# A change to a kernel

A Trainium2 kernel in raw Bass. Each change is traced through the code before it is run; then its result is given, and at the end why.

## The inputs

From the reference program:

~~~python
D_MODEL = 2048
BATCH = 1
SEQ = 256
DEPTH = 1
DEC_BATCH = 8
DEC_SEQ = 4
PAST_LEN = 1024
PAGE_SIZE = 128
HEAD_DIM = 64
D_MIX = D_MODEL
D_ATT = D_MIX // 4
D_SSD = D_MIX // 2
D_LRU = D_MIX - D_ATT - D_SSD
H_ATT = D_ATT // HEAD_DIM
H_SSD = D_SSD // HEAD_DIM
SSD_GROUPS = 2
SSD_STATE = 128
SSD_CHUNK = 128
CONV_W = 4
SSD_CONV_DIM = D_SSD + 2 * SSD_GROUPS * SSD_STATE
LRU_BLOCKS = D_LRU // HEAD_DIM
LRU_BW = D_LRU // LRU_BLOCKS
LRU_C = 8.0
D_FF = ((8 * D_MODEL // 3 + 127) // 128) * 128
Q_BLOCK = 128
RMS_EPS = 1e-6
IN_SIZES = (D_ATT, D_ATT, D_ATT, H_ATT, D_SSD, SSD_CONV_DIM, H_SSD, D_LRU, D_LRU)
N_IN = sum(IN_SIZES)
kernel_name = "hymba_fox_ssd_rglru_macaron_step"
F32 = jnp.float32
~~~

The reference program's inputs, by name, type and shape:

~~~text
x_prompt: float32 [1, 256, 2048]
x_sample: float32 [8, 4, 2048]
cache_k: float32 [1, 80, 128, 8, 64]
cache_v: float32 [1, 80, 128, 8, 64]
cache_logf: float32 [1, 80, 128, 8]
page_table: int32 [8, 8]
state_ssd: float32 [1, 8, 16, 64, 128]
state_ssd_conv: float32 [1, 8, 3, 1536]
state_lru: float32 [1, 8, 512]
state_lru_conv: float32 [1, 8, 3, 512]
ffn1_norm: float32 [1, 2048]
ffn1_w_gate: float32 [1, 2048, 5504]
ffn1_w_up: float32 [1, 2048, 5504]
ffn1_w_down: float32 [1, 5504, 2048]
mix_norm: float32 [1, 2048]
w_in: float32 [1, 2048, 5144]
fox_b_f: float32 [1, 8]
ssd_conv_w: float32 [1, 4, 1536]
ssd_conv_b: float32 [1, 1536]
ssd_dt_bias: float32 [1, 16]
ssd_a_log: float32 [1, 16]
ssd_d: float32 [1, 16]
ssd_norm: float32 [1, 1024]
lru_conv_w: float32 [1, 4, 512]
lru_conv_b: float32 [1, 512]
lru_w_a: float32 [1, 8, 64, 64]
lru_b_a: float32 [1, 512]
lru_w_x: float32 [1, 8, 64, 64]
lru_b_x: float32 [1, 512]
lru_lambda: float32 [1, 512]
w_out: float32 [1, 2048, 2048]
ffn2_norm: float32 [1, 2048]
ffn2_w_gate: float32 [1, 2048, 5504]
ffn2_w_up: float32 [1, 2048, 5504]
ffn2_w_down: float32 [1, 5504, 2048]
final_norm: float32 [2048]
~~~

## The kernel

This version passes the check below. Parts that the changes do not touch are left out, as marked.

~~~python
from contextlib import ExitStack
import numpy as np
import concourse.bass as bass
from concourse import mybir
F32 = mybir.dt.float32
F32R = mybir.dt.float32r
I32 = mybir.dt.int32
ACT = mybir.ActivationFunctionType
ALU = mybir.AluOpType
AX = mybir.AxisListType
P = 128
D = 2048
KT = D // P
NP_, ND, NT = 256, 8, 4
NS = ND * NT
N = NP_ + NS
DFF = 5504
FT = DFF // P
GROUPS = (15, 15, 13)
HG = max(GROUPS)
EPS = 1e-6
H_ATT, H_SSD, HD, ST = 8, 16, 64, 128
PAGE, PAGES = 128, 8
PAST = PAGE * PAGES
POOLP = 80
VRING = 4
SEGW = 3 * P + NS
CW = 4
HC = CW - 1
XBC, DSSD, DLRU = 1536, 1024, 512
XT_, LT_ = XBC // P, DLRU // P
LRU_C = 8.0
O_Q, O_K, O_V, O_F, O_Z = 0, 512, 1024, 1536, 1544
O_XBC, O_DT, O_G, O_U = 2568, 4104, 4120, 4632
BIG = 1.0e30
MIX = 1
IN_TILES, OUT_TILES = 41, 32
LOADS = 4
R_CW, R_CB, R_LW, R_LB, R_BA, R_BX, R_LAM, R_NRM = 0, 48, 60, 76, 80, 84, 88, 92
NPAR = 100
AT = {}
class Plan:
    def __init__(self, nc, at, end):
        self.nc, self.at, self.end = nc, at, end
    def __call__(self, name, shape, dtype=F32):
        size = 4 * int(np.prod(shape[1:]))
        t = self.nc.alloc_sbuf_tensor_at(name, list(shape), dtype, offset=self.at)
        AT[name] = self.at
        self.at += -(-size // 32) * 32
        assert self.at <= self.end, (name, self.at, self.end)
        return t
def build(nc, I, O):
    ctx = ExitStack()
    sems = {}
    def sem(name):
        if name not in sems:
            sems[name] = ctx.enter_context(nc.semaphore(name))
        return sems[name]
# ... lines 59 to 65 left out
    ident = fixed("ident", [P, P])
    ones = fixed("ones", [P, P])
# ... lines 68 to 75 left out
    sq = fixed("sq", [P, 2, N])
    ssum = fixed("ssum", [P, N])
    rs = fixed("rs", [P, 3, N])
    XAT = fixed.at
    xT = fixed("xT", [P, KT, N])
    ARENA = fixed.at
# ... lines 82 to 134 left out
    LATE = mix.at
# ... lines 136 to 165 left out
    def over(other, name, shape, dtype=F32):
        return Plan(nc, AT[other], SB1)(name, shape, dtype)
# ... lines 168 to 179 left out
    yT = Plan(nc, AT["xn_hi"], AT["xn_lo"])("yT", [P, KT, N])
    ynat = fin("ynat", [P, 3, D])
    bank = [ctx.enter_context(nc.psum_tensor(f"bank{i}", [P, 512], F32)) for i in range(8)]
    STAT = 7
# ... lines 184 to 193 left out
    XA0 = {(f, g): (f * 3 + g) * KT + f * MIX * OUT_TILES for f in range(2) for g in range(3)}
    XO0 = 3 * KT
    NORM = {"ffn1": (0, 0, 0), "mix": (1, XO0, 1), "ffn2": (1 + MIX, XA0[1, 0], 2), "final": (2 + MIX, XA0[1, 2] + KT, 3)}
    FN = [NORM["ffn1"][0], NORM["ffn2"][0]]
    def cols(w, k0, nk, c0, width=P):
        rows = w.rearrange("(k p) c -> p k c", p=P)
        return rows[:, k0:k0 + nk, bass.ds(c0, width)]
    def tile_ap(buf, slot, nk):
        return buf[:, slot, 0:nk * P]
    WG = [I["ffn1_w_gate"][0], I["ffn2_w_gate"][0]]
    WU = [I["ffn1_w_up"][0], I["ffn2_w_up"][0]]
    WD = [I["ffn1_w_down"][0], I["ffn2_w_down"][0]]
    IN0, OUT0 = seg["in"], seg["out"]
    T_Q, T_K, T_V, T_X, T_U, T_G, T_Z = 1, 5, 9, 13, 25, 29, 33
    IN_COL = [O_F] + [o + P * j for o, c in ((O_Q, 4), (O_K, 4), (O_V, 4), (O_XBC, 12), (O_U, 4), (O_G, 4), (O_Z, 8))
                      for j in range(c)]
    x_save = nc.dram_tensor("x_save", [P, KT, N], F32, kind="Internal").ap()
    suf_d = nc.dram_tensor("suf_d", [ND, H_ATT, PAST], F32, kind="Internal").ap()
    SC, CS, WDC = 0, 1, 2
    SR = slice(32, 48)
    SQ = [slice(NS * r, NS * (r + 1)) for r in range(4)]
    def sampled(ap):
        return ap.rearrange("p (b t) -> p b t", t=NT)
    def strided(ap, at, *dims):
        return bass.AP(ap.tensor, ap.offset + at, [list(ap.ap[0])] + [list(d) for d in dims])
    def windows(ap, at):
        return strided(ap, at, (HC + NT, ND), (1, NT))
    STEPS = [("in", 0), ("in", 1), ("in", 2), ("gates", 0), ("in", 3), ("gates", 1), ("in", 4), ("gates", 2), ("in", 5)]
# ... lines 222 to 224 left out
    def tile():
        return [("in", next(tiles))]
# ... lines 227 to 236 left out
    def ssd(n):
        return [("ssd", next(heads)) for _ in range(n)]
# ... lines 239 to 243 left out
    def out(n=1):
        return [("out", next(outs)) for _ in range(n)]
# ... lines 246 to 256 left out
    JOB = {}
# ... lines 258 to 276 left out
    def page_of(u):
        return (u // 32 * 4 + u % 4) * PAGES + u % 32 // 4
    def key_slot(r):
        return kts[:, r, :] if r < 2 else kvn[:, r - 2, 0:512]
    def value_slot(u):
        w = u - 32
        if w < 0:
            return u % VRING, u // VRING + 1
        slot = w % (2 * VRING)
        return slot, w // (2 * VRING) + 1 + (32 // VRING if slot < VRING else 0)
    def in_bank(t):
        return bank[t % 2 if t else 4]
    def side(*name):
        return bank[5 + JOB[name] % 3]
    def claim(pe, *name):
        j = JOB[name]
        if j >= 3:
            pe.wait_ge(sem(f"side_read{j % 3}"), j // 3)
        return side(*name)
    def side_done(*name):
        return sem(f"side_done{JOB[name] % 3}")
    def side_read(*name):
        return sem(f"side_read{JOB[name] % 3}")
    def take(eng, *name):
        eng.wait_ge(side_done(*name), JOB[name] // 3 + 1)
        return side(*name)
    def copied(eng, *name):
        eng.wait_ge(side_read(*name), JOB[name] // 3 + 1)
    def h0_of(name, u):
        t = I[name] if name in I else O[name]
        return t[0, 4 * (u % 2):4 * (u % 2) + 4, u // 2 * 2:u // 2 * 2 + 2].rearrange("b e p n -> (e p) b n")
    def masked_b(g, half):
        return bexp[:, 2 * g + half, 1536:2048].rearrange("p (b n) -> p b n", b=4)
    UP1 = seg["up", 1, 0]
    HALF = KT * P // 2
    def half_of(buf, slot, late):
        return buf[:, slot, late * HALF:(late + 1) * HALF]
    def copies(ap, n):
        return ap.unsqueeze(1).to_broadcast([ap.shape[0], n, ap.shape[1]])
    def seg_slot(h):
        return mseg[:, h % 3, :] if h % 3 < 2 else mseg3[:]
    def spread(ap, n):
        return ap.unsqueeze(2).to_broadcast([ap.shape[0], ap.shape[1], n])
    def back(ap):
        step, n = ap.ap[-1]
        return bass.AP(ap.tensor, ap.offset + step * (n - 1), [list(d) for d in ap.ap[:-1]] + [[-step, n]])
    def rows_of(blk):
        return P if blk < 2 else NS
    def toks(blk):
        return slice(blk * P, blk * P + rows_of(blk))
    PAIRS = ((slice(0, NP_), 0, slice(0, NP_)), (slice(NP_, 3 * P), 1, slice(P, NP_)),
# ... lines 328 to 330 left out
    def _(sp):
# ... lines 332 to 334 left out
        def load(base, it4, j, src, nk):
            i = base + j + it4
            if not isinstance(i, int) or i >= LOADS:
                sp.wait_ge(sem("lo_done"), i - LOADS + 1)
            elif i == 1:
                sp.wait_ge(sem("x_loaded1"), 16)
            elif i:
                sp.wait_ge(sem(f"raw_ready{i - 1}"), 16)
            slot = (base + j) % LOADS
            sp.dma_start(tile_ap(wraw, slot, nk).rearrange("p (k c) -> p k c", k=nk), src)\
                .then_inc(sem(f"raw_ready{slot}"), 16)
        for f in range(2):
# ... lines 347 to 362 left out
            if f == 0 and MIX:
# ... lines 364 to 371 left out
                def load_out(part, it4, j):
                    slot = (OUT0 + j) % LOADS
                    sp.wait_ge(sem("lo_done"), it4 + (OUT0 + part * KT + j - LOADS + 1))
                    for a, q in enumerate(((0, 3), (1, 2))[part]):
                        sp.dma_start(wraw[:, slot, a * 512:(a + 1) * 512].rearrange("p (k c) -> p k c", k=4),
                                     wo[:, q, :, bass.ds(it4 * P + j * P, P)])\
                            .then_inc(sem(f"wo_half{slot}" if a else f"raw_ready{slot}"), 16)
                def load_mix(n):
                    if n < IN_TILES:
                        load(IN0, 0, n, cols(win, 0, KT, IN_COL[n], P), KT)
                    else:
                        n -= IN_TILES
                        load_out(n // KT, 0, n % KT)
                def load_page(buf, slot, name, u):
                    at = page_of(u)
                    page = sp.value_load(pid[0:1, at:at + 1], min_val=0, max_val=POOLP - 1)
                    sp.dma_start(buf[:, slot, :],
                                 I[name][0].rearrange("n s h d -> (n s) (h d)")[bass.ds(page * PAGE, PAGE), :])\
                        .then_inc(sem(f"{name}_loaded{slot}"), 16)
                def value_page_free(u):
                    w = u - 32
                    if 4 <= w < 8:
                        sp.wait_ge(sem("scores_read"), 2)
                    elif w >= 8:
                        sp.wait_ge(sem("vpage_used"), u - 2 * VRING + 1)
                    elif u >= VRING:
                        sp.wait_ge(sem("vpage_used"), u - VRING + 1)
                def load_h0(u):
                    sp.dma_start(h0[:, u % 4, :].rearrange("q (j n) -> q j n", j=4), h0_of("state_ssd", u))\
                        .then_inc(sem(f"h0_loaded{u % 4}"), 16)
                AHEAD = LOADS - 1
# ... lines 403 to 435 left out
                    elif what == "merge":
                        sp.wait_ge(sem("lo_done"), IN0 + IN_TILES)
                        for u in range(4):
                            load_h0(u)
                    elif what == "unit" and i:
                        u = i - 1
                        copied(sp, "up", u)
                        sp.dma_start(h0_of("ssd_state_sample", u), snew[:, u % 2, :].rearrange("q (j n) -> q j n", j=4))\
                            .then_inc(sem(f"snew_stored{u % 2}"), 16)
                        if u + 4 < 2 * ND:
                            load_h0(u + 4)
                load_mix(IN_TILES + KT + AHEAD)
                with sp.Fori(1, KT // 4) as it:
                    for j in range(4):
                        load_out(1, it * 4, j)
        sp.wait_ge(sem("y_ready"), 6)
        sp.wait_ge(sem("y_ready2"), 6)
        for r in range(2):
            sp.dma_start(O["y_prompt"][0, r * P:(r + 1) * P, :], ynat[:, r, :]).then_inc(sem("stored"), 16)
        sp.dma_start(O["y_sample"].rearrange("b t d -> (b t) d"), ynat[0:NS, 2, :]).then_inc(sem("stored"), 16)
        sp.wait_ge(sem("stored"), 48)
        sp.wait_ge(sem("kv_stored"), 16 * 7)
        for q in range(2):
            sp.wait_ge(sem(f"hist_stored{q}"), 64)
            sp.wait_ge(sem(f"snew_stored{q}"), 16 * ND)
        sp.wait_ge(sem("lru_stored"), 16 * 2)
        sp.wait_ge(sem("state_stored"), 16 * 2)
    @block.gpsimd
    def _(pool):
        pool.memset(ident[:], 0.0).then_inc(sem("ident_zero"), 1)
        pool.memset(ones[:], 1.0).then_inc(sem("const_ready"), 1)
        pool.wait_ge(sem("ident_zero"), 1)
        pool.affine_select(out=ident[:], in_=ident[:], compare_op=ALU.not_equal, fill=1.0, base=0,
                           pattern=[[-1, P]], channel_multiplier=1).then_inc(sem("const_ready"), 1)
        pool.memset(tri[:], 1.0).then_inc(sem("pool_fill"), 1)
        pool.memset(tris[0:NS, :], 1.0).then_inc(sem("pool_fill"), 1)
# ... lines 472 to 505 left out
        for e in range(2):
# ... lines 507 to 510 left out
            for w, name in ((lwa, "lru_w_a"), (lwx, "lru_w_x")):
                pool.dma_start(w[half, :, half], I[name][0].rearrange("(c e) i j -> e i c j", e=2)[e])\
                    .then_inc(sem("small_loaded"), 16)
        def sum_square(n, k):
            pool.wait_ge(sem("squared"), n * KT + k + 1)
            if isinstance(k, int) and k == 0:
                if n:
                    pool.wait_ge(sem("stat_ready"), n)
                pool.tensor_copy(ssum[:], sq[:, 0, :]).then_inc(sem("summed"), 1)
            else:
                raise AssertionError
        def sum_rest(n, k, odd):
            pool.wait_ge(sem("squared"), n * KT + k + 1)
            pool.wait_ge(sem("summed"), n * KT + k)
            pool.tensor_tensor(ssum[:], ssum[:], sq[:, odd, :], ALU.add).then_inc(sem("summed"), 1)
        def sums(n):
            sum_square(n, 0)
            sum_rest(n, 1, 1)
            with pool.Fori(1, KT // 2) as it:
                sum_rest(n, it * 2, 0)
                sum_rest(n, it * 2 + 1, 1)
# ... lines 532 to 566 left out
        KO, VO = [O["k_prompt"][0, 0], O["k_sample"][0]], [O["v_prompt"][0, 0], O["v_sample"][0]]
        for step in STEPS:
# ... lines 569 to 574 left out
            elif what == "turn_gates":
                pool.wait_ge(sem("nat_ready"), 1)
                for b in range(2):
                    pool.dma_start(O["logf_prompt"][0, 0, toks(b), :], lfo[:, b, :]).then_inc(sem("kv_stored"), 16)
                pool.dma_start(O["logf_sample"][0].rearrange("b t h -> (b t) h"), lfo[0:NS, 2, :]).then_inc(sem("kv_stored"), 16)
            elif what == "turn_kv":
# ... lines 581 to 627 left out
            elif what == "state":
                copied(pool, "state", i)
                pool.dma_start(O["ssd_state_prompt"][0, 0, 8 * i:8 * i + 8].rearrange("(j e) p n -> (e p) j n", e=2),
                               sst[:, i, :].rearrange("q (j n) -> q j n", j=4)).then_inc(sem("state_stored"), 16)
            elif what == "ssd" and 1 <= i <= H_SSD:
                h = i - 1
                pool.wait_ge(sem("lseg_exp"), h + 1)
                if h == 0:
                    copied(pool, "cb", 1)
                if h >= 3:
                    take(pool, "y", (h - 3) // 2)
                for n, cs in ((P, slice(0, 3 * P)), (NS, slice(3 * P, SEGW))):
                    m = pool.tensor_tensor(seg_slot(h)[0:n, cs], lseg[0:n, h % 2, cs], cbm[0:n, h // 8, cs], ALU.mult)
                m.then_inc(sem("mseg_ready"), 1)
        sums(2)
        sums(3)
    @block.tensor
    def _(pe):
        pe.wait_ge(sem("const_ready"), 2)
        for b in range(2):
            for kg in range(4):
                to = bank[(1 + 4 * b + kg) % 8]
                if kg == 0:
                    pe.wait_ge(sem(f"x_loaded{b}"), 16)
                for k in range(4):
                    m = pe.transpose(to[:, k * P:(k + 1) * P], xnat[:, b, (4 * kg + k) * P:(4 * kg + k + 1) * P],
                                     ident[:])
                m.then_inc(sem("x_turned"), 1)
        pe.wait_ge(sem("x_loaded2"), 16)
        pe.wait_ge(sem("x_kept"), 1)
        for k in range(KT):
# ... lines 659 to 661 left out
        pe.wait_ge(sem("x_kept2"), 1)
        pe.transpose(bank[2][0:P, 0:64], gnat[:], ident[0:64, 0:64]).then_inc(sem("gains_turned"), 1)
        def turn_histories():
            pe.wait_ge(sem("params_loaded"), 8 * 16)
# ... lines 666 to 678 left out
        def stat(n):
            pe.wait_ge(sem("summed"), (n + 1) * KT)
            pe.matmul(bank[STAT][:, 0:N], ones[:], ssum[:], start=True, stop=True).then_inc(sem("stat_ready"), 1)
        def products(out, slot, k, nk, rhs_hi, rhs_lo, nth=None, col=None):
            nth = k if nth is None else nth
            col = k if col is None else col
            hi = whi[:, slot, col * P:(col + 1) * P]
            lo = wlo[:, slot, col * P:(col + 1) * P]
            pe.matmul(out, hi, rhs_hi, start=nth == 0, stop=False)
            pe.matmul(out, lo, rhs_hi, start=False, stop=False)
            return pe.matmul(out, hi, rhs_lo, start=False, stop=nth == nk - 1)
        LAST_K = [0, 1, 2, 3, 12, 13, 14, 15] + list(range(4, 12))
# ... lines 691 to 708 left out
        def mix_tensor():
            def one_row(rows, r, n=P):
                return ident[rows, r:r + 1].to_broadcast([rows.stop - rows.start, n])
            def turn(out, src, n=P):
                return pe.transpose(out, src, ident[0:n, 0:n])
            def turn_copies(out, src, many, n=P):
                if many == 1:
                    return turn(out, src, n)
                for r in range(many):
                    m = pe.matmul(out[r * NS:(r + 1) * NS, :], src, ident[0:n, 0:n], start=True, stop=True)
                return m
# ... lines 720 to 746 left out
            def key_scores(n):
# ... lines 748 to 750 left out
                if pg == 0:
# ... lines 752 to 754 left out
                    else:
                        pe.wait_ge(sem("x_added"), XO0)
                for p in range(4):
                    for r in range(4):
# ... lines 759 to 775 left out
            def out_tile(part, n, it4, first):
# ... lines 777 to 780 left out
                else:
                    pe.wait_ge(sem("x_added"), XO0 + part * KT + n + it4 - 1)
                for k in range(8):
                    if first and part == 0 and n == 0 and k in (0, 4):
# ... lines 785 to 793 left out
            for step in STEPS:
# ... lines 795 to 860 left out
                        pe.wait_ge(sem("x_added"), XO0)
# ... lines 862 to 922 left out
                elif what == "turn_x":
                    pe.wait_ge(sem("conv_silu"), 3)
                    for half in range(2):
                        to = claim(pe, "x", i, half)
                        for c in range(4):
                            src = xsT[:, 4 * half + c, toks(i)]
                            m = turn_copies(to[:, c * P:(c + 1) * P], src, 1 if i < 2 else 4)
                        m.then_inc(side_done("x", i, half), 1)
                    to = claim(pe, "b", i)
                    for c in range(2):
# ... lines 933 to 988 left out
                elif what == "mean":
# ... lines 990 to 992 left out
                    pe.wait_ge(sem("gsq_ready"), i + 1)
                    pe.matmul(to[:, NP_:N], ones[:], gsq[:, i, :], start=True, stop=True).then_inc(side_done("mean", i), 1)
            for j in range(4):
                out_tile(1, j, 0, True)
# ... lines 997 to 999 left out
        for f in range(2):
            if f:
                mix_tensor()
            for g, n in enumerate(GROUPS):
                base, ff0, xa0 = seg["up", f, g], FF0[f, g], XA0[f, g]
                for m in range(3):
                    if m == 0 and xa0:
                        pe.wait_ge(sem("x_added"), xa0 - 2)
                    if m == 1 and xa0:
                        pe.wait_ge(sem("x_added"), xa0)
                    if m == 2:
                        pe.wait_ge(sem("gated"), ff0 + 1)
# ... lines 1012 to 1019 left out
                def down(it4, j, first):
                    i = base + it4 + j
                    pe.wait_ge(sem("lo_done"), i + 1)
                    if first:
                        pe.wait_ge(sem("gated"), ff0 + n - 1 + (j >= 2))
                    else:
                        pe.wait_ge(sem("x_added"), xa0 + it4 + j - 3)
                    for k in range(n):
                        if first and j == 0 and k in (0, n - 1):
                            pe.wait_ge(sem("h_ready"), ff0 + (n - 1 if k == 0 else n))
                        last = products(bank[(base + j) % 4][:, 0:N], (base + j) % 2, k, n,
                                        h_hi[:, k, :], h_lo[:, k, :])
                    last.then_inc(sem("w_used"), 1)
                for j in range(4):
                    down(0, j, True)
                with pe.Fori(1, KT // 4) as it:
                    for j in range(4):
                        down(it * 4, j, False)
        pe.wait_ge(sem("summed"), 4 * KT)
        pe.matmul(bank[STAT][:, 0:3], ones[:], ones[:, 0:3], start=True, stop=True)
        for b in range(3):
            m = pe.matmul(bank[STAT][0:rows_of(b), b:b + 1], ssum[:, toks(b)], ones[:, 0:1], start=True, stop=True)
        m.then_inc(sem("stat_ready"), 1)
        for kg in range(4):
            for b in range(3):
                rows = P if b < 2 else NS
                t = 3 * kg + b
                if t >= 7:
                    pe.wait_ge(sem("y_ready2" if (t - 7) % 2 else "y_ready"), (t - 7) // 2 + 1)
                for k in range(4):
                    pe.wait_ge(sem("y_gained"), 4 * kg + k + 1)
                    m = pe.transpose(bank[t % 7][0:rows, k * P:(k + 1) * P], yT[:, 4 * kg + k, b * P:b * P + rows],
                                     ident[:])
                m.then_inc(sem("y_turned"), 1)
    @block.scalar
    def _(act):
        for n, name in enumerate(("ffn1_norm", "mix_norm", "ffn2_norm")):
            act.dma_start(gnat[n * KT:(n + 1) * KT, :], I[name][0].rearrange("(k p) -> k p", p=P))\
                .then_inc(sem("gains_loaded"), 16)
        act.dma_start(gnat[3 * KT:, :], I["final_norm"].rearrange("(k p) -> k p", p=P))\
            .then_inc(sem("gains_loaded"), 16)
        rows = ((R_CW, I["ssd_conv_w"][0].rearrange("w (c p) -> (w c) p", p=P)),
                (R_CB, I["ssd_conv_b"][0].rearrange("(c p) -> c p", p=P)),
                (R_LW, I["lru_conv_w"][0].rearrange("w (c p) -> (w c) p", p=P)),
                (R_LB, I["lru_conv_b"][0].rearrange("(c p) -> c p", p=P)),
                (R_BA, I["lru_b_a"][0].rearrange("(c p) -> c p", p=P)),
                (R_BX, I["lru_b_x"][0].rearrange("(c p) -> c p", p=P)),
                (R_LAM, I["lru_lambda"][0].rearrange("(c p) -> c p", p=P)),
                (R_NRM, I["ssd_norm"][0].rearrange("(c p) -> c p", p=P)))
        for r, src in rows:
            act.dma_start(pnat[r:r + src.shape[0], :], src).then_inc(sem("params_loaded"), 16)
        def square(n, k, odd, wait_pool):
            if wait_pool:
                act.wait_ge(sem("summed"), n * KT + k - 1)
            act.activation(sq[:, odd, :], xT[:, bass.ds(k, 1), :].rearrange("p o t -> p (o t)"), ACT.Square)\
                .then_inc(sem("squared"), 1)
        def hi(base, it4, j, nk):
            i = base + it4 + j
            slot = (base + j) % LOADS
            act.wait_ge(sem(f"raw_ready{slot}"), 16 * ((base + j) // LOADS + 1) + it4 * 4)
            if not isinstance(i, int) or i >= 2:
                act.wait_ge(sem("w_used"), i - 1)
            act.copy(tile_ap(whi, (base + j) % 2, nk), tile_ap(wraw, slot, nk)).then_inc(sem("hi_done"), 1)
        def hi_half(j, late):
            i = UP1 + j
            act.wait_ge(sem(f"raw_ready{i % LOADS}"), 16 * (i // LOADS + 1))
            if late:
                act.wait_ge(sem("w_used"), i - 1)
            act.copy(half_of(whi, i % 2, 1 - late), half_of(wraw, i % LOADS, late))\
                .then_inc(sem("hi_done" if late else "hi_half"), 1)
        for b in range(2):
            for kg in (1, 3):
                act.wait_ge(sem("x_turned"), 4 * b + kg + 1)
                act.copy(xT[:, 4 * kg:4 * kg + 4, b * P:(b + 1) * P],
                         bank[(1 + 4 * b + kg) % 8][:, :].rearrange("p (k t) -> p k t", k=4)).then_inc(sem("x_kept2"), 1)
        act.wait_ge(sem("x_turned"), 9)
        act.dma_start(histn[:, 0:XBC], I["state_ssd_conv"][0].rearrange("b w c -> (b w) c")).then_inc(sem("hist_loaded"), 16)
        act.dma_start(histn[:, XBC:], I["state_lru_conv"][0].rearrange("b w c -> (b w) c")).then_inc(sem("hist_loaded"), 16)
        act.dma_start(h0n[:], I["state_lru"][0]).then_inc(sem("hist_loaded"), 16)
        def silu(ff, par):
            act.wait_ge(sem("scaled"), ff + 1)
            act.activation(sg[:, par, :], sg[:, par, :], ACT.Silu).then_inc(sem("silu_done"), 1)
        def root(n):
            act.wait_ge(sem("mean_ready"), n + 1)
            act.activation(rs[:, 1, :], rs[:, 0, :], ACT.Ln).then_inc(sem("root_step"), 1)
            act.wait_ge(sem("root_step"), 2 * n + 1)
            act.activation(rs[:, 1, :], rs[:, 1, :], ACT.Exp, scale=-0.5).then_inc(sem("root_step"), 1)
        def round_x(n, k):
            act.activation(xn_hi[:, bass.ds(k, 1), :].rearrange("p o t -> p (o t)"),
                           xT[:, bass.ds(k, 1), :].rearrange("p o t -> p (o t)"), ACT.Copy,
                           scale=gains[:, n, bass.ds(k, 1)]).then_inc(sem("xhi_ready"), 1)
        X_DONE = [0, XO0, XO0 + OUT_TILES, XA0[1, 2] + KT]
        def finish_x(n, k, odd, wait_pool):
            if wait_pool:
                act.wait_ge(sem("summed"), n * KT + k - 1)
            act.wait_ge(sem("x_added"), k + (X_DONE[n] - KT + 1))
            if n < 3:
                round_x(n, k)
            square(n, k, odd, False)
        def mix_scalar():
            def hi_mix(n):
                if n < IN_TILES:
                    hi(IN0, 0, n, KT)
                else:
                    n -= IN_TILES
                    act.wait_ge(sem(f"wo_half{(OUT0 + n) % LOADS}"), 16 * (n // 4 + 1))
                    hi(OUT0, 0, n, 8)
# ... lines 1127 to 1129 left out
            for step in STEPS:
# ... lines 1131 to 1145 left out
                elif what == "lam":
                    act.wait_ge(sem("abs_ready"), 2)
                    act.activation(lam[:, 1, :], lam[:, 1, :], ACT.Exp, scale=-1.0).then_inc(sem("exp_ready"), 1)
                elif step == ("gates", 0):
                    act.wait_ge(sem("abs_ready"), 1)
                    act.activation(ps[0:72, 0:N], ps[0:72, 0:N], ACT.Exp, scale=-1.0).then_inc(sem("exp_ready"), 1)
                elif step == ("gates", 2):
                    act.wait_ge(sem("tables_ready"), 1)
                    act.wait_ge(sem("small_loaded"), 16 * 10)
                    act.activation(col[0:72, 3:4], col[0:72, 2:3], ACT.Exp).then_inc(sem("coef_ready"), 1)
                    act.wait_ge(sem("sums_ready"), 1)
                    act.activation(e48[0:72, :], sc48[0:72, CS, NP_:N], ACT.Exp)
                    act.activation(sc48[0:72, WDC, :], sc48[0:72, WDC, :], ACT.Exp).then_inc(sem("decay_ready"), 1)
                elif what == "turn_kv":
                    for b in range(3):
                        src = take(act, "v", b)
                        act.copy(kvn[0:rows_of(b), b, 512:], src[0:rows_of(b), :]).then_inc(side_read("v", b), 1)
                elif what == "prompt":
                    if i < H_ATT:
# ... lines 1165 to 1244 left out
                elif what == "ssd":
                    if i < H_SSD:
                        copied(act, "acs", i)
                        w, s = lseg[:, i % 2, 0:3 * P], lseg[0:NS, i % 2, 3 * P:]
                        act.activation(w, w, ACT.Exp)
                        act.activation(s, s, ACT.Exp).then_inc(sem("lseg_exp"), 1)
                elif what == "out":
                    hi_mix(IN_TILES + i + 1)
# ... lines 1253 to 1271 left out
                elif what == "mean":
                    copied(act, "mean", i)
                    act.activation(grs[:, 1, :], grs[:, 0, :], ACT.Ln).then_inc(sem("groot_step"), 1)
                    act.wait_ge(sem("groot_step"), 2 * i + 1)
                    act.activation(grs[:, 1, :], grs[:, 1, :], ACT.Exp, scale=-0.5).then_inc(sem("groot_step"), 1)
                elif what == "round":
                    g, half = step[1:]
# ... lines 1279 to 1332 left out
                        silu(it * 2 + (ff0 + 3 + m), (ff0 + 3 + m) % 2)
                base = seg["down", f, g]
                for j in range(4):
                    hi(base, 0, j, n)
                    if g == 2 and j >= 2:
                        finish_x(FN[f] + 1, j - 2, j % 2, False)
                with act.Fori(1, KT // 4) as it:
                    for j in range(4):
                        hi(base, it * 4, j, n)
                        if g == 2:
                            finish_x(FN[f] + 1, it * 4 + (j - 2), j % 2, True)
                if g == 2:
                    finish_x(FN[f] + 1, KT - 2, 0, True)
        finish_x(3, KT - 1, 1, True)
        act.wait_ge(sem("mean_ready"), 4)
        act.activation(rs[:, 1, 0:3], rs[:, 0, 0:3], ACT.Ln).then_inc(sem("root_step"), 1)
        act.wait_ge(sem("root_step"), 7)
        act.activation(rs[:, 1, 0:3], rs[:, 1, 0:3], ACT.Exp, scale=-0.5).then_inc(sem("root_step"), 1)
        for kg in range(4):
            for b in range(3):
                t = 3 * kg + b
                if t % 2:
                    rows = P if b < 2 else NS
                    act.wait_ge(sem("y_turned"), t + 1)
                    act.wait_ge(sem("newton"), 16)
                    act.activation(ynat[0:rows, b, kg * 512:(kg + 1) * 512], bank[t % 7][0:rows, :], ACT.Copy,
                                   scale=rs[0:rows, 2, b:b + 1]).then_inc(sem("y_ready2"), 1)
    @block.vector
    def _(dve):
        for b in range(2):
            for kg in (0, 2):
                dve.wait_ge(sem("x_turned"), 4 * b + kg + 1)
                dve.tensor_copy(xT[:, 4 * kg:4 * kg + 4, b * P:(b + 1) * P],
                                bank[(1 + 4 * b + kg) % 8][:, :].rearrange("p (k t) -> p k t", k=4))\
                    .then_inc(sem("x_kept"), 1)
        dve.wait_ge(sem("x_turned"), 9)
        dve.tensor_copy(xT[:, :, NP_:], bank[1][:, :].rearrange("p (k t) -> p k t", k=KT)).then_inc(sem("x_kept"), 1)
        dve.wait_ge(sem("gains_turned"), 1)
        dve.tensor_copy(gains[:].rearrange("p n k -> p (n k)"), bank[2][:, 0:64]).then_inc(sem("gains_kept"), 1)
        def root(n, w=N):
            root_mean(n, w)
            root_end(n, w)
        def root_mean(n, w=N):
            dve.wait_ge(sem("stat_ready"), n + 1)
            dve.tensor_scalar(rs[:, 0, 0:w], bank[STAT][:, 0:w], 1.0 / D, EPS, ALU.mult, ALU.add)\
                .then_inc(sem("mean_ready"), 1)
        def root_end(n, w=N):
            y, z, v = rs[:, 1, 0:w], rs[:, 2, 0:w], rs[:, 0, 0:w]
            dve.wait_ge(sem("root_step"), 2 * n + 2)
            dve.tensor_tensor(z, y, y, ALU.mult).then_inc(sem("newton"), 1)
            dve.wait_ge(sem("newton"), 4 * n + 1)
            dve.tensor_tensor(z, z, v, ALU.mult).then_inc(sem("newton"), 1)
            dve.wait_ge(sem("newton"), 4 * n + 2)
            dve.tensor_scalar(z, z, -0.5, 1.5, ALU.mult, ALU.add).then_inc(sem("newton"), 1)
            dve.wait_ge(sem("newton"), 4 * n + 3)
            dve.tensor_tensor(z, z, y, ALU.mult).then_inc(sem("newton"), 1)
            dve.wait_ge(sem("newton"), 4 * n + 4)
        def scale_y(k, added):
            dve.wait_ge(sem("x_added"), added)
            dve.tensor_scalar(yT[:, bass.ds(k, 1), :].rearrange("p o t -> p (o t)"),
                              xT[:, bass.ds(k, 1), :].rearrange("p o t -> p (o t)"), gains[:, 3, bass.ds(k, 1)], None,
                              ALU.mult).then_inc(sem("y_gained"), 1)
        def split_x(n, k):
            dve.wait_ge(sem("xhi_ready"), n * KT + k + 1)
            dve.scalar_tensor_tensor(out=xn_lo[:, bass.ds(k, 1), :].rearrange("p o t -> p (o t)"),
                                     in0=xT[:, bass.ds(k, 1), :].rearrange("p o t -> p (o t)"),
                                     scalar=gains[:, n, bass.ds(k, 1)],
                                     in1=xn_hi[:, bass.ds(k, 1), :].rearrange("p o t -> p (o t)").bitcast(F32),
                                     op0=ALU.mult, op1=ALU.subtract).then_inc(sem("xn_ready"), 1)
        def lo(base, it4, j, nk):
            i = base + it4 + j
            dve.wait_ge(sem("hi_done"), i + 1)
            s = (base + j) % 2
            dve.tensor_tensor(tile_ap(wlo, s, nk), tile_ap(wraw, (base + j) % LOADS, nk),
                              tile_ap(whi, s, nk).bitcast(F32), ALU.subtract).then_inc(sem("lo_done"), 1)
        def lo_half(j, late):
            i = UP1 + j
            if late:
                dve.wait_ge(sem("hi_done"), i + 1)
            else:
                dve.wait_ge(sem("hi_half"), j + 1)
            dve.tensor_tensor(half_of(wlo, i % 2, 1 - late), half_of(wraw, i % LOADS, late),
                              half_of(whi, i % 2, 1 - late).bitcast(F32), ALU.subtract)\
                .then_inc(sem("lo_done" if late else "lo_half"), 1)
        def pre(i, bk, ff, par):
            dve.wait_ge(sem("w_used"), i + 1)
            if not isinstance(ff, int) or ff >= 2:
                dve.wait_ge(sem("gated"), ff - 1)
            dve.tensor_tensor(sg[:, par, :], bank[bk][:, 0:N], rs[:, 2, :], ALU.mult).then_inc(sem("scaled"), 1)
        def gate(i, bk, ff, par, slot):
            dve.wait_ge(sem("w_used"), i + 1)
            if not isinstance(ff, int) or ff >= 2:
                dve.wait_ge(sem("h_ready"), ff - 1)
            dve.tensor_tensor(hm[:, par, :], bank[bk][:, 0:N], rs[:, 2, :], ALU.mult).then_inc(sem("up_scaled"), 1)
            dve.wait_ge(sem("up_scaled"), ff + 1)
            dve.wait_ge(sem("silu_done"), ff + 1)
# ... lines 1429 to 1433 left out
            dve.tensor_tensor(h_lo[:, bass.ds(slot, 1), :].rearrange("p o t -> p (o t)"), hm[:, par, :],
                              h_hi[:, bass.ds(slot, 1), :].rearrange("p o t -> p (o t)").bitcast(F32),
                              ALU.subtract).then_inc(sem("h_ready"), 1)
        def add_x(i, bk, n_add, before, k, scale):
            dve.wait_ge(sem("w_used"), i + 1)
            if before is not None:
                dve.wait_ge(sem("x_added"), before)
            xk = xT[:, bass.ds(k, 1), :].rearrange("p o t -> p (o t)")
            dve.scalar_tensor_tensor(out=xk, in0=bank[bk][:, 0:N], scalar=scale, in1=xk, op0=ALU.mult,
                                     op1=ALU.add).then_inc(sem("x_added"), 1)
        class Chain:
            n = 0
            def __call__(self, instruction):
                instruction.then_inc(sem("chain"), 1)
                self.n += 1
                dve.wait_ge(sem("chain"), self.n)
        chain = Chain()
        def absolute(e, v):
            dve.scalar_tensor_tensor(out=e, in0=v, scalar=-1.0, in1=v, op0=ALU.mult, op1=ALU.max)\
                .then_inc(sem("abs_ready"), 1)
        def softplus(v, e, s, p, q, nth):
            softplus_start(e, s, p, q, nth)
            softplus_end(v, s, p, q)
        def softplus_start(e, s, p, q, nth):
            dve.wait_ge(sem("exp_ready"), nth)
            chain(dve.tensor_scalar(s, e, 2.0, None, ALU.add))
            chain(dve.reciprocal(s, s))
            chain(dve.tensor_tensor(s, s, e, ALU.mult))
            chain(dve.tensor_tensor(p, s, s, ALU.mult))
            chain(dve.tensor_scalar(q, p, 1.0 / 17, None, ALU.mult))
        def softplus_end(v, s, p, q):
            for c in range(15, 1, -2):
                chain(dve.scalar_tensor_tensor(out=q, in0=q, scalar=1.0 / c, in1=p, op0=ALU.add, op1=ALU.mult))
            chain(dve.scalar_tensor_tensor(out=q, in0=q, scalar=1.0, in1=s, op0=ALU.add, op1=ALU.mult))
            chain(dve.tensor_scalar(v, v, 0.0, None, ALU.max))
            chain(dve.scalar_tensor_tensor(out=v, in0=q, scalar=2.0, in1=v, op0=ALU.mult, op1=ALU.add))
# ... lines 1470 to 1481 left out
        def keep_histories():
            dve.wait_ge(sem("hist_turned"), 1)
            dve.tensor_copy(params[:], bank[6][:, 0:NPAR])
            dve.tensor_copy(histT[:].rearrange("p c h -> p (c h)"), bank[4][:, 0:384])
            dve.tensor_copy(h0T[:].rearrange("p c b -> p (c b)"), bank[4][:, 384:416])
            dve.tensor_copy(masks[:].rearrange("p g (b t) -> p (g b) t", t=NT),
                            bank[4][:, 416:420].unsqueeze(1).to_broadcast([P, 2 * ND, NT])).then_inc(sem("masks_step"), 1)
        def out_add(n, part):
            dve.wait_ge(sem("w_used"), OUT0 + part * KT + n + 1)
            if part:
                dve.wait_ge(sem("x_added"), XO0 + n + 1)
            elif n == 0:
                dve.wait_ge(sem("x_back"), 16)
            dve.tensor_tensor(xT[:, n, :], xT[:, n, :], bank[n % 2][:, 0:N], ALU.add).then_inc(sem("x_added"), 1)
        def mix_vector():
            rms = rs[:, 2, :]
# ... lines 1498 to 1545 left out
            def split_samples(src):
                dve.wait_ge(sem("b_high"), 1)
                dve.tensor_tensor(bsp[SQ[3], :], src[SQ[3], 0:256], bsp[SQ[3], :].bitcast(F32), ALU.subtract)\
                    .then_inc(side_read("b", 2), 1)
                dve.wait_ge(sem("xw_high"), 1)
                dve.tensor_tensor(xw[SQ[2], :], xsn[SQ[2], 2, :], xw[SQ[2], :].bitcast(F32), ALU.subtract)\
                    .then_inc(sem("xw_ready"), 1)
            scratch = [ps[0:72, c * N:(c + 1) * N] for c in range(3)] + [bias[0:72, 0:N]]
            def lo_mix(n):
                if n < IN_TILES:
                    lo(IN0, 0, n, KT)
                else:
                    lo(OUT0, 0, n - IN_TILES, 8)
# ... lines 1559 to 1847 left out
        for f in range(2):
# ... lines 1849 to 1854 left out
            for g, n in enumerate(GROUPS):
                base, ff0, xa0 = seg["up", f, g], FF0[f, g], XA0[f, g]
                for m in range(3):
# ... lines 1858 to 1878 left out
                    if m == 0 and g == 0:
                        if f == 0:
                            for k in range(KT):
                                dve.wait_ge(sem("squared"), k + 1)
                                if k == 0:
                                    dve.tensor_copy(ssum[:], sq[:, 0, :]).then_inc(sem("summed"), 1)
                                else:
                                    dve.wait_ge(sem("summed"), k)
                                    dve.tensor_tensor(ssum[:], ssum[:], sq[:, k % 2, :], ALU.add).then_inc(sem("summed"), 1)
                            lo(0, 0, 2, KT)
                            root(FN[f])
# ... lines 1890 to 1919 left out
                              it * 4 + (xa0 - KT + j) if g or f else None, it * 4 + (j - 1), 0.5)
                        if g == 2:
                            if f:
                                scale_y(it * 4 + (j - 1), it * 4 + (xa0 + j))
                            else:
                                split_x(1, it * 4 + (j - 2))
        add_x(base + KT - 1, (base + KT - 1) % 4, 0, xa0, KT - 1, 0.5)
        scale_y(KT - 1, xa0 + KT)
        root(3, 3)
        for kg in range(4):
            for b in range(3):
                t = 3 * kg + b
                if t % 2 == 0:
                    rows = P if b < 2 else NS
                    dve.wait_ge(sem("y_turned"), t + 1)
                    dve.tensor_scalar(ynat[0:rows, b, kg * 512:(kg + 1) * 512], bank[t % 7][0:rows, :],
                                      rs[0:rows, 2, b:b + 1], None, ALU.mult)\
                        .then_inc(sem("y_ready"), 1)
_OUTS = {
    "y_prompt": (1, NP_, D), "y_sample": (ND, NT, D),
    "k_prompt": (1, 1, NP_, H_ATT, HD), "v_prompt": (1, 1, NP_, H_ATT, HD), "logf_prompt": (1, 1, NP_, H_ATT),
    "k_sample": (1, ND, NT, H_ATT, HD), "v_sample": (1, ND, NT, H_ATT, HD), "logf_sample": (1, ND, NT, H_ATT),
    "ssd_state_prompt": (1, 1, H_SSD, HD, ST), "ssd_conv_prompt": (1, 1, HC, XBC),
    "ssd_state_sample": (1, ND, H_SSD, HD, ST), "ssd_conv_sample": (1, ND, HC, XBC),
    "lru_state_prompt": (1, 1, DLRU), "lru_conv_prompt": (1, 1, HC, DLRU),
    "lru_state_sample": (1, ND, DLRU), "lru_conv_sample": (1, ND, HC, DLRU),
}
_INS = ["x_prompt", "x_sample", "cache_k", "cache_v", "cache_logf", "page_table", "state_ssd", "state_ssd_conv",
        "state_lru", "state_lru_conv", "ffn1_norm", "ffn1_w_gate", "ffn1_w_up", "ffn1_w_down", "mix_norm", "w_in",
        "fox_b_f", "ssd_conv_w", "ssd_conv_b", "ssd_dt_bias", "ssd_a_log", "ssd_d", "ssd_norm", "lru_conv_w",
        "lru_conv_b", "lru_w_a", "lru_b_a", "lru_w_x", "lru_b_x", "lru_lambda", "w_out", "ffn2_norm",
        "ffn2_w_gate", "ffn2_w_up", "ffn2_w_down", "final_norm"]
def kernel(**inputs):
    import concourse.bacc as _bacc
    from concourse.bass_utils import run_bass_kernel_spmd as _run
    nc = _bacc.Bacc("TRN2", target_bir_lowering=False, num_devices=1, dynamic_dma_scratch_size=4096)
    arrays = {k: np.ascontiguousarray(inputs[k]) for k in _INS}
    I = {k: nc.dram_tensor(k, a.shape, mybir.dt.from_np(a.dtype), kind="ExternalInput").ap() for k, a in arrays.items()}
    O = {k: nc.dram_tensor("out_" + k, shape, F32, kind="ExternalOutput").ap() for k, shape in _OUTS.items()}
    build(nc, I, O)
    r = _run(nc, [arrays], core_ids=[0])
    return tuple(r.results[0]["out_" + k] for k in _OUTS)
~~~

## The check

Each version is built for the chip and then run in the instruction-level simulator with its race detector on. The run must end, and the outputs must be finite and agree with the reference within bounds. A version can fail by a data race, a semaphore race, a deadlock, NaN or inf, wrong values, a read of memory that it has not written, or a refusal by the build. The simulator fills memory that was never written with NaN and refuses most reads of bytes that still belong to an earlier tile.

## Change 1, to the kernel above

~~~diff
--- before.py
+++ after.py
@@ -448,12 +448,14 @@
                 with sp.Fori(1, KT // 4) as it:
                     for j in range(4):
                         load_out(1, it * 4, j)
-        sp.wait_ge(sem("y_ready"), 6)
-        sp.wait_ge(sem("y_ready2"), 6)
-        for r in range(2):
-            sp.dma_start(O["y_prompt"][0, r * P:(r + 1) * P, :], ynat[:, r, :]).then_inc(sem("stored"), 16)
+        for half in range(2):
+            c = slice(half * D // 2, (half + 1) * D // 2)
+            sp.wait_ge(sem("y_ready"), 3 * half + 3)
+            sp.wait_ge(sem("y_ready2"), 3 * half + 3)
+            for r in range(2):
+                sp.dma_start(O["y_prompt"][0, r * P:(r + 1) * P, c], ynat[:, r, c]).then_inc(sem("stored"), 16)
         sp.dma_start(O["y_sample"].rearrange("b t d -> (b t) d"), ynat[0:NS, 2, :]).then_inc(sem("stored"), 16)
-        sp.wait_ge(sem("stored"), 48)
+        sp.wait_ge(sem("stored"), 80)
         sp.wait_ge(sem("kv_stored"), 16 * 7)
         for q in range(2):
             sp.wait_ge(sem(f"hist_stored{q}"), 64)
@@ -640,7 +642,12 @@
                     m = pool.tensor_tensor(seg_slot(h)[0:n, cs], lseg[0:n, h % 2, cs], cbm[0:n, h // 8, cs], ALU.mult)
                 m.then_inc(sem("mseg_ready"), 1)
         sums(2)
-        sums(3)
+        sum_square(3, 0)
+        sum_rest(3, 1, 1)
+        with pool.Fori(1, KT // 2 - 1) as it:
+            sum_rest(3, it * 2, 0)
+            sum_rest(3, it * 2 + 1, 1)
+        sum_rest(3, KT - 2, 0)
     @block.tensor
     def _(pe):
         pe.wait_ge(sem("const_ready"), 2)
@@ -1035,22 +1042,29 @@
                 with pe.Fori(1, KT // 4) as it:
                     for j in range(4):
                         down(it * 4, j, False)
-        pe.wait_ge(sem("summed"), 4 * KT)
+        def turn_y(t):
+            kg, b = t // 3, t % 3
+            rows = rows_of(b)
+            if t >= 7:
+                pe.wait_ge(sem("y_ready2" if (t - 7) % 2 else "y_ready"), (t - 7) // 2 + 1)
+            for k in range(4):
+                pe.wait_ge(sem("y_gained"), 4 * kg + k + 1)
+                m = pe.transpose(bank[t % 7][0:rows, k * P:(k + 1) * P], yT[:, 4 * kg + k, b * P:b * P + rows],
+                                 ident[:])
+            m.then_inc(sem("y_turned"), 1)
+        pe.wait_ge(sem("x_added"), XA0[1, 2] + KT - 1)
+        for t in range(3):
+            turn_y(t)
         pe.matmul(bank[STAT][:, 0:3], ones[:], ones[:, 0:3], start=True, stop=True)
+        pe.wait_ge(sem("summed"), 4 * KT - 1)
+        pe.wait_ge(sem("squared"), 4 * KT)
         for b in range(3):
-            m = pe.matmul(bank[STAT][0:rows_of(b), b:b + 1], ssum[:, toks(b)], ones[:, 0:1], start=True, stop=True)
+            to = bank[STAT][0:rows_of(b), b:b + 1]
+            pe.matmul(to, ssum[:, toks(b)], ones[:, 0:1], start=True, stop=False)
+            m = pe.matmul(to, sq[:, 1, toks(b)], ones[:, 0:1], start=False, stop=True)
         m.then_inc(sem("stat_ready"), 1)
-        for kg in range(4):
-            for b in range(3):
-                rows = P if b < 2 else NS
-                t = 3 * kg + b
-                if t >= 7:
-                    pe.wait_ge(sem("y_ready2" if (t - 7) % 2 else "y_ready"), (t - 7) // 2 + 1)
-                for k in range(4):
-                    pe.wait_ge(sem("y_gained"), 4 * kg + k + 1)
-                    m = pe.transpose(bank[t % 7][0:rows, k * P:(k + 1) * P], yT[:, 4 * kg + k, b * P:b * P + rows],
-                                     ident[:])
-                m.then_inc(sem("y_turned"), 1)
+        for t in range(3, 12):
+            turn_y(t)
     @block.scalar
     def _(act):
         for n, name in enumerate(("ffn1_norm", "mix_norm", "ffn2_norm")):
@@ -1345,9 +1359,7 @@
                     finish_x(FN[f] + 1, KT - 2, 0, True)
         finish_x(3, KT - 1, 1, True)
         act.wait_ge(sem("mean_ready"), 4)
-        act.activation(rs[:, 1, 0:3], rs[:, 0, 0:3], ACT.Ln).then_inc(sem("root_step"), 1)
-        act.wait_ge(sem("root_step"), 7)
-        act.activation(rs[:, 1, 0:3], rs[:, 1, 0:3], ACT.Exp, scale=-0.5).then_inc(sem("root_step"), 1)
+        act.activation(rs[:, 1, 0:3], rs[:, 0, 0:3], ACT.Sqrt).then_inc(sem("root_step"), 1)
         for kg in range(4):
             for b in range(3):
                 t = 3 * kg + b
@@ -1378,7 +1390,12 @@
                 .then_inc(sem("mean_ready"), 1)
         def root_end(n, w=N):
             y, z, v = rs[:, 1, 0:w], rs[:, 2, 0:w], rs[:, 0, 0:w]
-            dve.wait_ge(sem("root_step"), 2 * n + 2)
+            if n == 3:
+                dve.wait_ge(sem("root_step"), 7)
+                dve.reciprocal(y, y).then_inc(sem("root_turned"), 1)
+                dve.wait_ge(sem("root_turned"), 1)
+            else:
+                dve.wait_ge(sem("root_step"), 2 * n + 2)
             dve.tensor_tensor(z, y, y, ALU.mult).then_inc(sem("newton"), 1)
             dve.wait_ge(sem("newton"), 4 * n + 1)
             dve.tensor_tensor(z, z, v, ALU.mult).then_inc(sem("newton"), 1)
~~~

### Trace

1. Hunks in order.
 - sp: `ynat` stored in column halves, waiting on `y_ready`/`y_ready2`; `stored` total 80.
 - pool: `sums(3)` unrolled so that `ssum` leaves out tile 15; `summed` ends one lower.
 - pe: `turn_y(t)`; transposes t = 0, 1, 2 into banks 0, 1, 2 move ahead of the statistic, behind a wait on `x_added`; the statistic in bank 7 adds `sq[:, 1, ...]` with a second matmul per token block.
 - act: one `Sqrt` replaces Ln and Exp on `rs[:, 1, 0:3]`.
 - dve: `root_end(3)` waits for `root_step` 7, then takes a reciprocal with a new semaphore `root_turned`.

2. Store halves. Even t increments `y_ready`, odd t `y_ready2`. Tiles t = 0..5 are kg 0 and 1, columns 0..1023, three even and three odd. Half 0 waits for 3 and 3, half 1 for 6 and 6. The column slices are 0:1024 and 1024:2048. DMAs are 2*2 + 1 = 5, so 5*16 = 80 matches `sp.wait_ge(sem("stored"), 80)`. The sample store follows the 6 and 6 waits. Each y counter rises on one engine, in program order. Closed.

3. Pool count. k = 0 and k = 1, then `Fori(1, KT // 2 - 1)` gives it = 1..6, so k = 2..13, then k = 14. That is 15 increments on top of 48: `summed` ends at 63 = 4*KT - 1. The last call waits for `squared` 63 and `summed` 62. On act, `finish_x(3, KT - 1, 1, True)` waits for `summed` 48 + 15 - 1 = 62, which k = 13 delivers; k = 13 was the last pool reader of `sq[:, 1, :]`. So tile 15's square lands in slot 1 with no reader left on pool, and stays there. Closed.

4. Statistic. PE waits for `summed` 63 and `squared` 64, so `ssum` holds k = 0..14 and `sq[:, 1]` holds k = 15. Each pair has start=True and then start=False with no other matmul between. The Trainium skill's PSUM page says start clears the written bits of the whole bank over the quadrants written; the next block's clear therefore falls after the earlier pair has finished and removes no data. The preliminary `ones` matmul writes [128, 3], so rows 32..127 of column 2 are finite. Its earlier place against DVE's read of bank 7 in `root(2)`: `x_added` 127 stands behind that read in DVE's order, since gating needs `rs[:, 2]`. Closed.

5. Sqrt and reciprocal. `root_step` stands at 6 after n = 0..2; Sqrt makes 7, which DVE awaits. The reciprocal works in place on SBUF and is followed by `dve.wait_ge(sem("root_turned"), 1)` before the multiply reads y. The input is a mean plus EPS, positive, and 128/2048 + EPS on the filler rows. Newton counts 13..16 are unchanged, and act waits for `newton` 16 before it uses `rs[:, 2]`. Closed.

6. Which banks do the early transposes meet? `turn_y(0)` writes `bank[0]`, `turn_y(1)` bank 1, `turn_y(2)` bank 2. The preceding users are the down tiles: PE writes `bank[(base + j) % 4]`, and DVE reads `(base + KT - 1) % 4` in the last `add_x`. The value of base is needed. The lines filling `seg` are left out, but the indices are global counts: `pe.wait_ge(sem("lo_done"), i + 1)`, `add_x` on `w_used` i + 1, and raw-slot counts `16 * ((base + j) // LOADS + 1)`, which allow no gaps.

7. The sum of tiles. One FFN has 43 gate and 43 up tiles and 3*16 down tiles: 86 + 48 = 134. The two-tiles-per-ff figure agrees with the `gated` waits, which give j >= 2 to the last pair's banks. Then 41 input and 32 output tiles: IN0 = 134, OUT0 = 175, `UP1` = 207. In the second FFN: up 207..236, down 237..252; up 253..282, down 283..298; up 299..324, down from 325 to 340. So base = 325, and the last tile, i = 340, sits in bank 340 % 4 = 0. Tiles 337, 338 and 339 (k = 12, 13, 14) sit in banks 1, 2 and 3.

8. What does the new wait cover? `XA0[1, 2]` = 5*16 + 32 = 112, so `pe.wait_ge(sem("x_added"), XA0[1, 2] + KT - 1)` asks for 127. The adds of this group carry `x_added` from 112 to 128; 127 is reached when k = 14 has been added, from bank 3. The add of k = 15, which reads bank 0, makes 128. Banks 1 and 2 are free at 127; bank 0 is not.

9. Could another wait hold `turn_y(0)` back? Its `y_ready` wait needs t >= 7. Inside it, `y_gained` is asked for 1, 2, 3, 4, reached by `scale_y(0)` to `scale_y(3)`, many adds earlier. The waits for `summed` 63 and `squared` 64 come only after `turn_y(2)`. Only `squared` 64 would have implied the last add, through `finish_x`'s `x_added` 128.

10. The schedule. The explicit `x_added` wait of PE's last down tile asks for 112 + 12 + 3 - 3 = 124, and DVE may already have reached 127 when tile 340 finishes. PE order puts the transpose after the tile's matmuls, but not after DVE's read. When the last matmul raises `w_used` to 341, DVE may start `add_x(base + KT - 1, ...)` on `bank[0][:, 0:N]`, N = 288, while PE passes its wait and writes bank 0, columns 0..511, on the same partitions. If 127 comes later, the next DVE work is `scale_y(14, ...)` and then that same add, so PE is still released first. No increment orders the read before the write. The PSUM page warns that a TensorE write and a VectorE read on one bank and quadrant at once raise an error, with wrong data read.

11. Remaining places. `turn_y(3)` to `turn_y(6)` use banks 3..6 behind `squared` 64, which covers every add. `turn_y(7)` on keep their `y_ready` waits. `yT` columns for kg 0 are gated by `y_gained`. No cycle appears: the last add needs only `w_used` 341, raised before `turn_y(0)`.

12. Weighing. Stores, sums, statistic and root all close. The one fault is the first transpose into bank 0: a wait of 127 where the bank's last reader is the 128th add. No schedule orders the two, so the forecast is a data race in PSUM bank 0 between PE's transpose and DVE's final `add_x`. A corrupted last tile of x would be a consequence met after it.

Verdict before the run: it fails with a data race (chance of passing: 6 in 100).

### Result

The version failed with a data race.

~~~text
PsumBankConflict: PSUM bank conflict (core 0): DVE READ(bank0) and the earlier PE WRITE(bank0) both use PSUM bank 0, partitions 0-31, and nothing orders them: the earlier instruction is PE instruction #16340 and engine DVE is only synchronized with PE instructions through #16336.
Prior Instruction I-14360 :  PE Matmult wait:S[y_gained]>=4 out=[dt.float32@bank0_set+384:[[512, 128], [1, 128]]] in=[dt.float32@ident_54_set:[[128, 128], [1, 128]], dt.float32@yT_149_set+864:[[4608, 128], [1, 128]]] start_tensor_calc=True stop_tensor_calc=True is_transpose=True tile_size=(128, 128) tile_position=(0, 0)  update:S[y_turned]++1
Current Instruction I-19021 : DVE TensorScalarPtr wait:S[x_added]>=112 out=[dt.float32@xT_67_set+4320:[[4608, 128], [1, 288]]] in=[dt.float32@bank0_set:[[512, 128], [1, 288]], 0.5, dt.float32@xT_67_set+4320:[[4608, 128], [1, 288]]] op0=AluOpType.mult reverse0=False op1=AluOpType.add reverse1=False apply_transpose=False is_tensor_scalar_addr=False is_scalar_tensor_tensor=True is_tensor_tensor_scan=False negate_second_output=False  update:S[x_added]++1
~~~

## Trying a fix

Steps 6 to 10 of the trace found this fault. PE #16340, a transpose in `turn_y(0)`, writes bank0, while DVE's last `add_x`, I-19021, reads it. DVE is synchronized with PE only through #16336. The wait `XA0[1, 2] + KT - 1` (127) must become 128.

~~~diff
--- before.py
+++ after.py
@@ -1053,5 +1053,5 @@
                                  ident[:])
             m.then_inc(sem("y_turned"), 1)
-        pe.wait_ge(sem("x_added"), XA0[1, 2] + KT - 1)
+        pe.wait_ge(sem("x_added"), XA0[1, 2] + KT)
         for t in range(3):
             turn_y(t)
~~~

The 128th increment comes from the DVE instruction that reads bank 0, so PE cannot write there first. Banks 1 and 2 were read earlier in DVE order. The last add needs only `w_used` 341, raised before the wait, so no cycle forms. Transposes still precede the statistic. The remaining risk is a hidden fault in the paired statistic matmuls, the Sqrt or the halved stores; their counts close, so a pass is likely. Chance of passing: 90 in 100.

The patched version passed the check.

The run confirms that waiting for `x_added` 128 ends the race; the patched version was not run on a chip. The patch cures the fault. It gives up the overlap with the last add, also for banks 1 and 2, which need less. "The last add needs only `w_used` 341", in the try and in step 11, is inexact: `add_x` with `before=xa0` also waits for `x_added` 112, long reached, so no cycle arises. The count 341 rests on the left-out lines that fill `seg`.

## Why change 1 failed

Before the change, the transposes stood behind `pe.wait_ge(sem("summed"), 4 * KT)`. There 64 sums need 64 squares, and `finish_x` for k = 15 waits for `x_added` 128.

The rule is on the Trainium skill's PSUM page: a TensorE write and a VectorE read of one bank and quadrant must be ordered. By that page, if they overlap on a chip, an error is raised and the read mostly returns wrong data (not run).

The trace in hindsight. Steps 7 and 8 decided it: the last down tile sits in bank 0, and the wait falls one short. Recounted: 134 + 41 + 32 = 207, then 30 + 16 + 30 + 16 + 26 = 118 gives 325, and 325 + 15 = 340. Step 7 rested on the left-out lines that fill `seg`; the message bears out its bank. It also agrees with step 9, since the transpose's printed wait, `y_gained` 4, does not imply the last add. The closures of the store, sum, statistic and root steps are supported by the patched version, which keeps those lines and passed, though no run tested one of them alone.

To carry over. When PSUM writes are moved ahead of a wait, work out for each bank and quadrant they now write which read or write by each other engine comes last before them, and check that something orders it before the new write; where that is a wait on a count, the count must cover that very access. Here 127 left out the 128th add.
